# A change to a kernel

A Trainium2 kernel in raw Bass. Each change is traced through the code before it is run; then its result is given, and at the end why.

## The inputs

From the reference program:

~~~python
D_MODEL = 1024
BATCH = 1
SEQ = 512
DEPTH = 2
HEAD_DIM = 64
N_GROUPS = 4
GROUP_WIDTH = D_MODEL // N_GROUPS
D_MIX = N_GROUPS * GROUP_WIDTH
A_Q_HEADS = GROUP_WIDTH // HEAD_DIM
A_KV_HEADS = 2
D_Q_HEADS = GROUP_WIDTH // HEAD_DIM
D_KV_HEADS = 2
B_HEADS = GROUP_WIDTH // HEAD_DIM
C_HEADS = GROUP_WIDTH // HEAD_DIM
CONV_WIDTH = 3
WINDOW = 128
BLOCK = 128
GRID_W = 64
AXIS_DIM = HEAD_DIM // 2
ROPE_THETA = 10000.0
D_FF = 4 * D_MODEL
LN_EPS = 1e-5
RMS_EPS = 1e-6
DN_ALPHA = (2 * DEPTH) ** 0.25
DN_BETA = (8 * DEPTH) ** -0.25
NEG_INF = -1e30
SPLIT_SIZES = (
    A_Q_HEADS * HEAD_DIM, A_KV_HEADS * HEAD_DIM, A_KV_HEADS * HEAD_DIM,
    GROUP_WIDTH, GROUP_WIDTH, GROUP_WIDTH,
    GROUP_WIDTH,
    D_Q_HEADS * HEAD_DIM, D_KV_HEADS * HEAD_DIM, D_KV_HEADS * HEAD_DIM,
)
D_IN_PROJ = 2048
kernel_name = 'hymba_style_hybrid_encoder'
_drawn_inputs = setup_inputs
def setup_inputs(seed: int = 0) -> dict:
    key = jax.random.key(seed)
    ks = jax.random.split(key, 16)
    f32 = jnp.float32
    nrm = lambda k, shape: jax.random.normal(k, shape, dtype=f32)
    return {
        'x': nrm(ks[0], (BATCH, SEQ, D_MODEL)),
        'ln_in_g': 1.0 + 0.02 * nrm(ks[1], (D_MODEL,)),
        'ln_in_b': 0.02 * nrm(ks[2], (D_MODEL,)),
        'w_in': nrm(ks[3], (DEPTH, D_MODEL, D_IN_PROJ)) * D_MODEL ** -0.5,
        'conv_w': nrm(ks[4], (DEPTH, CONV_WIDTH, GROUP_WIDTH)) * CONV_WIDTH ** -0.5,
        'sink': 0.5 * nrm(ks[5], (DEPTH, A_Q_HEADS)),
        'qn_g': 1.0 + 0.02 * nrm(ks[6], (DEPTH, HEAD_DIM)),
        'kn_g': 1.0 + 0.02 * nrm(ks[7], (DEPTH, HEAD_DIM)),
        'grp_g': 1.0 + 0.02 * nrm(ks[8], (DEPTH, D_MIX)),
        'w_out': nrm(ks[9], (DEPTH, D_MIX, D_MODEL)) * (D_MIX ** -0.5) * DN_BETA,
        'ln1_g': 1.0 + 0.02 * nrm(ks[10], (DEPTH, D_MODEL)),
        'ln1_b': 0.02 * nrm(ks[11], (DEPTH, D_MODEL)),
        'w1': nrm(ks[12], (DEPTH, D_MODEL, D_FF)) * (D_MODEL ** -0.5) * DN_BETA,
        'w2': nrm(ks[13], (DEPTH, D_FF, D_MODEL)) * (D_FF ** -0.5) * DN_BETA,
        'ln2_g': 1.0 + 0.02 * nrm(ks[14], (DEPTH, D_MODEL)),
        'ln2_b': 0.02 * nrm(ks[15], (DEPTH, D_MODEL)),
    }
def setup_inputs(seed=0):
    import zlib
    import numpy as np
    out = dict(_drawn_inputs(seed))
    spreads = {}
    factors = {'sink': 8.0, 'qn_g': 8.0, 'kn_g': 8.0, 'grp_g': 5.751}
    for name, (base, spread) in spreads.items():
        noise = np.random.default_rng([zlib.crc32(name.encode()), seed]).standard_normal(out[name].shape)
        drawn = base * np.exp(spread * noise) if base else spread * noise
        out[name] = __import__('jax').numpy.asarray(drawn.astype(out[name].dtype))
    for name, factor in factors.items():
        out[name] = (out[name] * factor).astype(out[name].dtype)
    return out
~~~

## The kernel

This version passes the check below. Parts that the changes do not touch are left out, as marked.

~~~python
import math
from contextlib import ExitStack
import numpy as np
import concourse.bass as bass
from concourse import mybir
F32 = mybir.dt.float32
F32R = mybir.dt.float32r
ALU = mybir.AluOpType
ACT = mybir.ActivationFunctionType
AX_X = mybir.AxisListType.X
P = 128
D_MODEL = 1024
SEQ = 512
DEPTH = 2
HEAD_DIM = 64
GROUP = 256
D_FF = 4 * D_MODEL
# ... lines 18 to 21 left out
LN_EPS = 1e-5
RMS_EPS = 1e-6
ALPHA = (2 * DEPTH) ** 0.25
A_HEADS = 4
TOK = SEQ // P
KT = D_MODEL // P
BANK = 512
# ... lines 29 to 35 left out
CHUNKS = D_FF // D_MODEL
CHUNK_BLOCKS = 8
MLP0 = IN_BLOCKS + OUT_BLOCKS
BLOCKS = MLP0 + CHUNKS * CHUNK_BLOCKS
# ... lines 40 to 49 left out
CHUNK_ADDS = 14
LANDED = (MLP0 // RAW + 2 * CHUNKS, MLP0 // RAW + 3 * CHUNKS)
QK = GROUP + P
QK_HEADS = QK // HEAD_DIM
UNITS = 32
HALF = SEQ // 2 + 1
COL_CONV, COL_GRP, COL_HEADS, COL_SINK = 0, 6, 10, 14
N_COLS = 18
PER_LAYER = dict(
    w_hi=MLP0 + CHUNKS * CHUNK_OPERANDS, w_lo=MLP0 + CHUNKS * CHUNK_OPERANDS, w_sum=4 * CHUNKS, gained_hi=3, gained_lo=3, w_hi_part=2 * (PARTS - 1), w_lo_part=2 * (PARTS - 1), products=MLP_G0 + CHUNKS * CHUNK_G,
    turned=4 * TOK, h_hi=4 * TOK, h_lo=4 * TOK,
    stats=12, moments=6, row_sum=2, neg_mean=2, row_square=2, var_ready=8, rstd=8, centred=16, normed=16, rows=32,
    param=32,
    qk_gain=TOK, qk_square=TOK, dv_copied=TOK, qk_sum=TOK, qk_eps=TOK, qk_rstd=1, qk_unit=TOK,
    rope_cos=TOK, rope_sin=2 * TOK, qk_roped=2 * TOK, tk_copied=2 * TOK, aq_hi=4, aq_lo=4, bu_copied=2,
    conv_step=8, conv_out=2, group_square=4, square_added=2, square_sum=2,
    mix_hi=12, mix_lo=10, fourier_lo=2, square_mean=10, group_rstd=10,
    qk_turned=6, k_hi=4, k_lo=4, dq_copied=2, dq_hi=4, dq_lo=2, dq_moved=32, freq=2, freq_copied=2, mixed=2, sine_copied=2, folded=2, fourier_step=4, fourier_out=2,
    scores=UNITS, biased=16, row_max=UNITS, neg_max=UNITS, sink_exp=16, probs=UNITS, denom=4,
    inv_denom=8, head_out=8, out_square=8, mix_turned=8, prob_turned=UNITS, prob_copied=UNITS, attended=UNITS,
    added=4 * 8 + CHUNKS * CHUNK_ADDS, relu=32, hidden_square=32, hidden_sum=16 * CHUNKS, hidden_hi=12 * CHUNKS, hidden_lo=12 * CHUNKS,
# ... lines 71 to 81 left out
PAIRS = UNITS // 2
def pair(p):
    return [u for u in (2 * p, 2 * p + 1) if 0 <= u < UNITS]
# ... lines 85 to 107 left out
def build(nc, x_in, w_in, cols_in, rows_in, qk_gain_in, rope_in, dist_in, dft_in, head_dft_in, ident_first_in, out):
    ctx = ExitStack()
    with ctx:
# ... lines 111 to 116 left out
        def place(name, shape, dt=F32, at=None):
            size = 4 * math.prod(shape[1:])
            offset = top[0] if at is None else at
            t = nc.alloc_sbuf_tensor_at(name, list(shape), dt, offset=offset)
            if at is None:
                top[0] += (size + 31) // 32 * 32
                assert top[0] <= nc.sbuf_usable_end, (name, top[0])
            return t, offset
        x, _ = place("x", [P, TOK, D_MODEL])
        h_hi, at_hi = place("h_hi", [P, KT, SEQ], F32R)
        h_lo, at_lo = place("h_lo", [P, KT, SEQ], F32R)
        mix_hi, _ = place("mix_hi", [P, KT, SEQ], F32R, at=at_hi)
        mix_lo, _ = place("mix_lo", [P, KT, SEQ], F32R, at=at_lo)
        w_raw, _ = place("w_raw", [P, RAW, BLOCK])
        w_hi, _ = place("w_hi", [P, RING, BLOCK], F32R)
        w_lo, _ = place("w_lo", [P, RING, BLOCK], F32R)
        hid_hi, at_hid = place("hid_hi", [P, HALF_KT, 7, HALF_TOK], F32R)
        hid_lo, _ = place("hid_lo", [P, HALF_KT, 7, HALF_TOK], F32R)
# ... lines 135 to 145 left out
        ak_twice, _ = place("ak_twice", [P, TOK, GROUP], at=rest[0])
        dq = share("dq", [P, 2, SEQ])
        dq_lo, _ = place("dq_lo", [P, 2, SEQ], F32R, at=rest[0] - 4 * 2 * SEQ)
        dk_twice, _ = place("dk_twice", [P, TOK, GROUP], at=rest[0])
# ... lines 150 to 153 left out
        bz, _ = place("bz", [P, 2, SEQ], F32, at=at_bz)
        stage = share("stage", [P, STAGES, BANK])
        rest[0] = at_bz + 4 * 2 * SEQ
        head_out, _ = place("head_out", [P, 2, GROUP], F32, at=at_bz + 4 * SEQ)
        at_bo = rest[0]
        bo = share("bo", [P, 2, SEQ])
        dq_even, _ = place("dq_even", [P, 2, SEQ], F32R, at=at_bo)
        dk_hi, _ = place("dk_hi", [P, 2, SEQ], F32R, at=at_hid + 4 * TOK * (GROUP + P))
        co, _ = place("co", [P, 2, SEQ], F32, at=at_lo + 4 * 4 * SEQ)
        ak_hi, _ = place("ak_hi", [P, 2, SEQ], F32R, at=at_hi + 4 * 6 * SEQ)
        ak_lo, _ = place("ak_lo", [P, 2, SEQ], F32R, at=at_lo + 4 * 6 * SEQ)
        sqg, _ = place("sqg", [P, 2, SEQ], F32, at=at_y)
# ... lines 166 to 169 left out
        freq, _ = place("freq", [P, 2, BANK], F32, at=at_sqd)
        head_square, _ = place("head_square", [P, GROUP], F32, at=at_sqd)
        sine, _ = place("sine", [P, 2, SEQ - HALF], F32, at=at_sqd + 4 * 2 * BANK)
        rows, at_rows = place("rows", [P, 2 * D_MODEL])
        aq, _ = place("aq", [P, 2, 2, SEQ], F32R, at=at_rows)
        hid_sum, _ = place("hid_sum", [P, 4, HALF_TOK], F32, at=at_rows)
        qk_gain, _ = place("qk_gain", [P, QK])
        cols, _ = place("cols", [P, N_COLS])
        folded = share("folded", [P, TOK, GROUP])
        dist = share("dist", [P, 3 * P])
        dft, _ = place("dft", [P, TOK // 2, SEQ], F32, at=at_third)
        rope, _ = place("rope", [P, 2, TOK, HEAD_DIM], F32, at=at_third + 4 * (TOK // 2) * SEQ)
        head_dft, _ = place("head_dft", [P, 2, P], F32, at=at_third + 4 * ((TOK // 2) * SEQ + 2 * TOK * HEAD_DIM))
        ident_first, _ = place("ident_first", [P, P + 2 * KT])
        ident, first = ident_first[:, 0:P], ident_first[:, P:P + 2 * KT]
        ones, _ = place("ones", [P, 1])
        half_neg, _ = place("half_neg", [P, TOK * QK_HEADS])
        bn, _ = place("bn", [P, TOK, 2, 6])
        moments, _ = place("moments", [P, TOK, 2])
        row_sum, _ = place("row_sum", [P, 2])
        neg_mean, _ = place("neg_mean", [P, 2])
        row_square, _ = place("row_square", [P, 2])
        var_eps, _ = place("var_eps", [P, TOK])
        rstd, _ = place("rstd", [P, TOK])
        qk_ss, _ = place("qk_ss", [P, TOK, QK_HEADS])
        qk_r, _ = place("qk_r", [P, TOK, QK_HEADS])
        mean_sq, _ = place("mean_sq", [P, 4, TOK])
        group_r, _ = place("group_r", [P, 4, TOK])
        mx, _ = place("mx", [P, 2])
        neg_mx, _ = place("neg_mx", [P, 2])
        p_sum, _ = place("p_sum", [P, 2, 4])
        sink_e, _ = place("sink_e", [P, 2, 4])
        den, _ = place("den", [P, 2, 4])
        inv, _ = place("inv", [P, 2, 4])
        head_ss, _ = place("head_ss", [P, 2])
        bank = [ctx.enter_context(nc.psum_tensor(f"bank{i}", [P, BANK], F32)) for i in range(8)]
# ... lines 206 to 223 left out
        def wait(eng, l, name, n):
            eng.wait_ge(sems[name], at_(l, name, n))
# ... lines 226 to 244 left out
        def _(sp):
# ... lines 246 to 264 left out
            with sp.Fori(0, DEPTH) as l:
# ... lines 266 to 306 left out
                with sp.If(l < DEPTH - 1):
                    sp.wait_ge(sems["w_lo"], operand(l, CHUNKS - 1, T3 + 1))
                    sp.dma_start(w_raw[:, 1, :], w_in[bass.ds((l + 1) * BLOCKS + 1, 1)].rearrange("a p n -> p (a n)")).then_inc(w_landed[1], 16)
                    sp.wait_ge(sems["w_lo"], operand(l, CHUNKS - 1, B21 + 1))
                    sp.dma_start(w_third[:], w_in[bass.ds((l + 1) * BLOCKS, 1)].rearrange("a p n -> p (a n)")).then_inc(third_landed, 16)
            for t in range(TOK):
                for half in range(2):
                    sp.wait_ge(sems["normed"], DEPTH * PER_LAYER["normed"] + 2 * t + half + 1)
# ... lines 315 to 318 left out
        def _(pe):
# ... lines 320 to 325 left out
            def turn_half(l, which, t, half):
                wait(pe, l, "normed", 2 * TOK * which + 2 * t + half + 1)
                for c in range(4):
                    ct = 4 * half + c
                    last = pe.transpose(turn_bank(which, t, half)[:, c * P:(c + 1) * P], x[:, t, ct * P:(ct + 1) * P], ident)
                last.then_inc(sems["turned"], 1)
# ... lines 332 to 364 left out
            with pe.Fori(0, DEPTH) as l:
# ... lines 366 to 432 left out
                def scores(u):
# ... lines 434 to 440 left out
                    if u >= 2:
                        wait(pe, l, "probs", u - 1)
# ... lines 443 to 463 left out
                def side(k):
                    item = SIDE[k]
                    b = bank[6 + k % 2]
                    if k < 2:
                        wait(pe, l, "k_lo", 2 + k + 1)
                    else:
                        before = SIDE[k - 2][0]
                        if before == "s":
                            wait(pe, l, "square_mean", kind_before(k - 2, "s") + 1)
                        else:
                            wait(pe, l, "added", adds_before(k - 2) + 1)
                    if item[0] == "s":
                        g = item[1]
                        wait(pe, l, "square_added", g + 1)
                        for t in range(TOK):
                            last = pe.matmul(b[:, t:t + 1], sqg[:, 0, t * P:(t + 1) * P], ones[:], start=True, stop=True)
                        last.then_inc(sems["square_sum"], 1)
                    elif item[0] == "w":
                        _, g, t, n = item
                        if (t, n) == (0, 0):
                            block_ready(l, IN_BLOCKS + g)
                        if g == 0:
                            wait(pe, l, "mix_lo", 2)
                        elif g == 1:
                            wait(pe, l, "fourier_lo", 2)
                        else:
                            wait(pe, l, "mix_lo", 2 + 4 * (g - 2) + t + 1)
                        for j in range(2):
                            c = 2 * g + j
                            last = three(b[:], mix_hi[:, c, t * P:(t + 1) * P], mix_lo[:, c, t * P:(t + 1) * P],
                                         *w_cols(IN_BLOCKS + g, j, D_MODEL, n * BANK, BANK), j == 0, j == 1)
                        last.then_inc(sems["products"], 1)
                def turn_stream(t):
                    name, n = (("probs", UNITS), ("prob_copied", UNITS), ("mix_lo", 10), ("added", 32))[t]
                    wait(pe, l, name, n)
                    turn_half(l, 1, t, 0)
                    turn_half(l, 1, t, 1)
                for ct in range(2):
                    wait(pe, l, "freq_copied", ct + 1)
                    done = 0
# ... lines 504 to 508 left out
                side(0)
# ... lines 510 to 515 left out
                def turn_probs(u):
                    _, _, _, _, k0, k1 = unit(u)
                    wait(pe, l, "probs", u + 1)
                    if u >= 2:
                        wait(pe, l, "prob_copied", u - 1)
# ... lines 521 to 523 left out
                def take_values(u):
                    in_d, j, kv, qb, k0, k1 = unit(u)
                    wait(pe, l, "prob_copied", u + 1)
                    if u == 0:
                        wait(pe, l, "fourier_out", 2)
                    if u % 4 == 0 and u >= 8:
                        wait(pe, l, "mix_lo", 2 + u // 4 - 1)
# ... lines 531 to 537 left out
                for p in range(PAIRS):
# ... lines 539 to 541 left out
                    for k in sides_of(p):
                        side(k)
                    for u in pair(p - 2):
                        take_values(u)
                    if quad_turned_in(p) is not None:
                        turn_quad(quad_turned_in(p))
                    for u in pair(p - 1):
                        turn_probs(u)
                turn_stream(0)
                for u in pair(PAIRS - 2):
                    take_values(u)
                for u in pair(PAIRS - 1):
                    turn_probs(u)
                turn_quad(6)
                for u in pair(PAIRS - 1):
                    take_values(u)
                last_sides = list(sides_of(PAIRS))
                side(last_sides[0])
                turn_quad(7)
                side(last_sides[1])
                turn_stream(1)
                side(last_sides[2])
                side(last_sides[3])
# ... lines 565 to 576 left out
                def half_product(a, b, dst, t, kt, first):
                    q = slice(t * P, (t + 1) * P)
                    s_hi, s_lo = hid_hi[:, kt, a, q], hid_lo[:, kt, a, q]
                    m_hi, m_lo = w_cols(SLOT[b], kt, BANK, 0, BANK)
# ... lines 581 to 586 left out
                def halves(c, last_chunk):
                    def added(n):
                        pe.wait_ge(sems["added"], l * PER_LAYER["added"] + c * CHUNK_ADDS + (32 + n))
                    def hidden_ready(n):
                        pe.wait_ge(sems["hidden_lo"], l * 12 * CHUNKS + c * 12 + n)
# ... lines 592 to 635 left out
                def chunk(c, last_chunk):
                    for m in range(8):
                        if m in (2, 6, 7):
                            pe.wait_ge(sems["added"], l * PER_LAYER["added"] + c * CHUNK_ADDS + (32 - CHUNK_ADDS + {2: 10, 6: 13, 7: 14}[m]))
# ... lines 640 to 645 left out
        def _(act):
# ... lines 647 to 666 left out
            def split_in_chunk(l, c, i):
                if i in (T1, T2, T3, T4):
                    act.wait_ge(sems["w_sum"], l * (4 * CHUNKS) + c * 4 + ((T1, T2, T3, T4).index(i) + 1))
                elif i in (B22, B21):
                    act.wait_ge(third_landed, l * (48 * CHUNKS) + c * 48 + (16 if i == B22 else 32))
# ... lines 672 to 677 left out
            def split_of_next_chunk(l, c, i):
                if i == 0:
                    act.wait_ge(third_landed, l * (48 * CHUNKS) + c * 48 + 48)
# ... lines 681 to 700 left out
            for half in range(2):
                act.wait_ge(sems["centred"], 2 + half + 1)
                act.copy(rows[:, half * BANK:(half + 1) * BANK], first_row(0, half)[:]).then_inc(first_kept, 1)
            with act.Fori(0, DEPTH) as l:
# ... lines 705 to 742 left out
                def exponents(u):
# ... lines 744 to 748 left out
                    if in_d:
                        wait(act, l, "prob_turned", u - STAGES + 1)
                        act.activation(stage[:, u % STAGES, 0:n], bank[u % 2][:, 0:n], ACT.Exp, bias=bias,
                                       scale=HEAD_DIM ** -0.5, accum_out=p_sum[:, quad, i:i + 1]).then_inc(sems["probs"], 1)
                    else:
# ... lines 754 to 756 left out
                        act.activation(stage[:, u % STAGES, 0:n], stage[:, u % STAGES, 0:n], ACT.Exp, bias=bias,
                                       accum_out=p_sum[:, quad, i:i + 1]).then_inc(sems["probs"], 1)
# ... lines 759 to 803 left out
                def copy_turned(u):
# ... lines 805 to 808 left out
                    act.copy(pT[:, u % 2, 0:(k1 - k0) * P], bank[2 + u % 2][:, 0:(k1 - k0) * P]).then_inc(sems["prob_copied"], 1)
# ... lines 810 to 812 left out
                for p in range(PAIRS):
# ... lines 814 to 827 left out
                    if p in (2, 4):
                        j = p // 2 - 1
                        wait(act, l, "mix_lo", 2)
# ... lines 831 to 848 left out
                def chunk(c, last):
                    def squared(m):
                        act.wait_ge(sems["products"], l * PER_LAYER["products"] + c * CHUNK_G + (MLP_G0 + m + 1))
                        if m >= 2:
                            act.wait_ge(sems["hidden_hi"], l * (12 * CHUNKS) + c * 12 + 3 * (m // 2 - 1) + 2)
                            if m % 2 == 0:
                                act.wait_ge(sems["hidden_sum"], l * (16 * CHUNKS) + c * 16 + 4 * (m // 2))
                            else:
                                act.wait_ge(sems["hidden_lo"], l * (12 * CHUNKS) + c * 12 + 3 * (m // 2 - 1) + 2)
                        act.activation(y[:, m % 2, :], bank[m][:], ACT.Relu, scale=ALPHA ** -0.5).then_inc(sems["relu"], 1)
# ... lines 859 to 865 left out
                    def sums(i):
                        act.wait_ge(sems["hidden_sum"], l * (16 * CHUNKS) + c * 16 + 4 * (i + 1))
# ... lines 868 to 886 left out
                with act.Fori(0, CHUNKS - 1) as c:
                    chunk(c, False)
                chunk(CHUNKS - 1, True)
                def row_moments(t):
                    junk = y[:].rearrange("p a n -> p (a n)")
                    if t == 0:
                        wait(act, l, "hidden_lo", 12 * CHUNKS)
                    else:
                        wait(act, l, "row_square", t)
                    wait(act, l, "added", 32 + CHUNK_ADDS * (CHUNKS - 1) + 8 + t + 1)
                    act.activation(junk, x[:, t, :], ACT.Copy, accum_out=row_sum[:, t:t + 1]).then_inc(sems["row_sum"], 1)
                    wait(act, l, "row_sum", t + 1)
                    act.activation(neg_mean[:, t:t + 1], row_sum[:, t:t + 1], ACT.Copy, scale=-1.0 / D_MODEL).then_inc(sems["neg_mean"], 1)
                    wait(act, l, "neg_mean", t + 1)
                    act.activation(junk, x[:, t, :], ACT.Square, bias=neg_mean[:, t:t + 1], accum_out=row_square[:, t:t + 1])\
                       .then_inc(sems["row_square"], 1)
# ... lines 903 to 906 left out
                row_moments(0)
                with act.If(l < DEPTH - 1):
                    act.wait_ge(third_landed, (l + 1) * (48 * CHUNKS))
                    split_parts(0, w_third[:])
                row_moments(1)
                with act.If(l < DEPTH - 1):
                    act.wait_ge(w_landed[1], (l + 1) * (16 * LANDED[1]) + 16)
                    split_parts(1, w_raw[:, 1, :])
                    stream_high(l + 1, 0, 0, 0)
                    stream_high(l + 1, 0, 0, 1)
        @block.vector
        def _(dve):
            dve.memset(ones[:], 1.0).then_inc(const_set, 1)
            dve.memset(half_neg[:], -0.5).then_inc(const_set, 1)
            def split(l, b):
                wait(dve, l, "w_hi", b + 1)
                dve.tensor_tensor(w_lo[:, b % RING, :], w_raw[:, b % RAW, :], w_hi[:, b % RING, :].bitcast(F32),
                                  ALU.subtract).then_inc(sems["w_lo"], 1)
            def split_gained_half(l, b, j):
# ... lines 926 to 930 left out
                dve.scalar_tensor_tensor(out=w_lo[:, b % RING, c], in0=w_raw[:, b % RAW, c], scalar=cols[:, g:g + 1],
                                         in1=w_hi[:, b % RING, c].bitcast(F32), op0=ALU.mult, op1=ALU.subtract)\
# ... lines 933 to 937 left out
            def sum_weights(l, c, i):
# ... lines 939 to 944 left out
                elif i == T2:
                    dve.wait_ge(sems["w_lo"], operand(l, c, T1 + 1))
                    dve.wait_ge(third_landed, l * (48 * CHUNKS) + c * 48 + 16)
                elif i == T3:
                    dve.wait_ge(sems["w_sum"], l * (4 * CHUNKS) + c * 4 + 2)
                else:
                    dve.wait_ge(sems["w_lo"], operand(l, c, T2 + 1))
                    dve.wait_ge(third_landed, l * (48 * CHUNKS) + c * 48 + 32)
# ... lines 953 to 963 left out
            def row_stats(t, n):
                dve.bn_stats(bn[:, t, n, :], x[:, t, n * BANK:(n + 1) * BANK]).then_inc(sems["stats"], 1)
            def variance(t, stats_done, moments_done, eps=LN_EPS / ALPHA ** 2):
                counted = dve.to_reg(stats_done)
                dve.wait_ge(x_landed[t] if t else x_half_landed[1], 16)
                dve.wait_ge(sems["stats"], counted)
                dve.bn_aggr(moments[:, t, :], bn[:, t, :, :].rearrange("p a b -> p (a b)")).then_inc(sems["moments"], 1)
                dve.wait_ge(sems["moments"], moments_done)
                dve.tensor_scalar(var_eps[:, t:t + 1], moments[:, t, 1:2], eps, None, ALU.add).then_inc(sems["var_ready"], 1)
            def variance_of_squares(l, t):
                wait(dve, l, "row_square", t + 1)
                dve.tensor_scalar(var_eps[:, t:t + 1], row_square[:, t:t + 1], 1.0 / D_MODEL, LN_EPS / ALPHA ** 2, ALU.mult, ALU.add)\
                   .then_inc(sems["var_ready"], 1)
            def centre(k, t, moments_done=None):
                if moments_done is not None:
                    dve.wait_ge(sems["moments"], moments_done)
                dve.wait_ge(sems["rows"], 16 * k)
                for half in range(2):
                    c = slice(half * BANK, (half + 1) * BANK)
                    if moments_done is None:
                        dve.scalar_tensor_tensor(out=x[:, t, c], in0=x[:, t, c], scalar=neg_mean[:, t:t + 1], in1=rows[:, c],
                                                 op0=ALU.add, op1=ALU.mult).then_inc(sems["centred"], 1)
                    else:
                        dve.scalar_tensor_tensor(out=x[:, t, c], in0=x[:, t, c], scalar=moments[:, t, 0:1], in1=rows[:, c],
                                                 op0=ALU.subtract, op1=ALU.mult).then_inc(sems["centred"], 1)
            def scale(k, t):
                dve.wait_ge(sems["rstd"], 4 * k + (t + 1))
                for half in range(2):
                    dve.wait_ge(sems["centred"], 8 * k + (2 * t + half + 1))
                    c = slice(half * BANK, (half + 1) * BANK)
                    dve.scalar_tensor_tensor(out=x[:, t, c], in0=x[:, t, c], scalar=rstd[:, t:t + 1],
                                             in1=rows[:, D_MODEL + half * BANK:D_MODEL + (half + 1) * BANK],
                                             op0=ALU.mult, op1=ALU.add).then_inc(sems["normed"], 1)
            def first_of_layer(l, t):
                return l * 6 + (4 + t + 1)
            def normalise_first(l, t):
                centre(2 * l + 1, t, first_of_layer(l, t))
                scale(2 * l + 1, t)
            def low_half(l, which, t, half):
                wait(dve, l, "h_hi", 8 * which + 2 * t + half + 1)
                src, dst = turned_half(which, t, half)
                dve.tensor_tensor(h_lo[dst], src, h_hi[dst].bitcast(F32), ALU.subtract).then_inc(sems["h_lo"], 1)
            def stream_low(l, which, t):
                low_half(l, which, t, 0)
                low_half(l, which, t, 1)
            def input_stats(t):
# ... lines 1010 to 1012 left out
                variance(t, 2 * t + 2, t + 1, LN_EPS)
            def first_norm(t):
                def row(which, half):
# ... lines 1016 to 1019 left out
                    return rows[:, half * BANK:(half + 1) * BANK]
                halves = [slice(half * BANK, (half + 1) * BANK) for half in range(2)]
                dve.wait_ge(sems["moments"], t + 1)
                for half, c in enumerate(halves):
                    dve.scalar_tensor_tensor(out=x[:, t, c], in0=x[:, t, c], scalar=moments[:, t, 0:1], in1=row(0, half),
                                             op0=ALU.subtract, op1=ALU.mult).then_inc(sems["centred"], 1)
                dve.wait_ge(sems["rstd"], t + 1)
                for half, c in enumerate(halves):
                    dve.wait_ge(sems["centred"], 2 * t + half + 1)
                    dve.scalar_tensor_tensor(out=x[:, t, c], in0=x[:, t, c], scalar=rstd[:, t:t + 1], in1=row(1, half),
                                             op0=ALU.mult, op1=ALU.add).then_inc(sems["normed"], 1)
# ... lines 1031 to 1044 left out
            with dve.Fori(0, DEPTH) as l:
# ... lines 1046 to 1049 left out
                for t in range(TOK):
# ... lines 1051 to 1053 left out
                    dve.tensor_tensor(qkr[:, t, :], bank[t][:, 0:QK], qk_gain[:], ALU.mult).then_inc(sems["qk_gain"], 1)
# ... lines 1055 to 1063 left out
                for t in range(TOK):
                    heads = qkr[:, t, :].rearrange("p (h d) -> p h d", h=QK_HEADS)
                    dve.tensor_tensor(heads, heads, qk_r[:, t, :].unsqueeze(2).to_broadcast([P, QK_HEADS, HEAD_DIM]),
                                      ALU.mult).then_inc(sems["qk_unit"], 1)
                for t in range(TOK):
# ... lines 1069 to 1072 left out
                    dve.tensor_tensor(rope_a[:].rearrange("p (h d) -> p h d", h=QK_HEADS), heads,
                                      rope[:, 0:1, t, :].to_broadcast([P, QK_HEADS, HEAD_DIM]), ALU.mult).then_inc(sems["rope_cos"], 1)
# ... lines 1075 to 1077 left out
                    for f in range(2):
# ... lines 1079 to 1082 left out
                        dve.tensor_tensor(dst, src, for_heads, ALU.mult).then_inc(sems["rope_sin"], 1)
                    wait(dve, l, "rope_cos", t + 1)
                    wait(dve, l, "rope_sin", 2 * t + 2)
                    dve.tensor_tensor(qkr[:, t, 0:GROUP], rope_a[:, 0:GROUP], rope_b[:, 0:GROUP], ALU.add).then_inc(sems["qk_roped"], 1)
                    dve.tensor_tensor(dk_twice[:, t, :].rearrange("p (h c d) -> p h c d", h=2, c=2),
                                      twice(rope_a[:, GROUP:QK]), twice(rope_b[:, GROUP:QK]), ALU.add).then_inc(sems["qk_roped"], 1)
# ... lines 1089 to 1104 left out
                for j in range(2):
# ... lines 1106 to 1109 left out
                    dve.tensor_tensor(z, bank[4 + j][:], z, ALU.mult).then_inc(sems["conv_step"], 1)
                    wait(dve, l, "conv_step", 4 * j + 1)
                    dve.tensor_scalar(o, z, tap[1], None, ALU.mult).then_inc(sems["conv_step"], 1)
                    wait(dve, l, "conv_step", 4 * j + 2)
                    dve.scalar_tensor_tensor(out=o[:, 1:SEQ], in0=z[:, 0:SEQ - 1], scalar=tap[0], in1=o[:, 1:SEQ],
                                             op0=ALU.mult, op1=ALU.add).then_inc(sems["conv_step"], 1)
                    wait(dve, l, "conv_step", 4 * j + 3)
                    dve.scalar_tensor_tensor(out=o[:, 0:SEQ - 1], in0=z[:, 1:SEQ], scalar=tap[2], in1=o[:, 0:SEQ - 1],
                                             op0=ALU.mult, op1=ALU.add).then_inc(sems["conv_step"], 1)
                split_gained_half(l, 10, 0)
                split_gained_half(l, 10, 1)
                for j in range(2):
                    wait(dve, l, "products", 14 + j + 1)
                    wait(dve, l, "conv_step", 4 * j + 4)
                    dve.tensor_tensor(bo[:, j, :], bank[6 + j][:], bo[:, j, :], ALU.mult).then_inc(sems["conv_out"], 1)
# ... lines 1125 to 1128 left out
                def mix_low(g, j, src):
                    c = 2 * g + j
                    wait(dve, l, "mix_hi", c + 1)
                    dve.scalar_tensor_tensor(out=mix_lo[:, c, :], in0=src, scalar=cols[:, COL_GRP + c:COL_GRP + c + 1],
                                             in1=mix_hi[:, c, :].bitcast(F32), op0=ALU.mult, op1=ALU.subtract).then_inc(sems["mix_lo"], 1)
                def mean_square(dst, src, done):
                    dve.tensor_scalar(dst, src, ALPHA ** 2 / GROUP, ALPHA ** 2 * RMS_EPS, ALU.mult, ALU.add).then_inc(sems["square_mean"], 1)
                def scale_quad(q):
# ... lines 1137 to 1139 left out
                    if q < 4:
                        dve.tensor_tensor(den[:, b, :], p_sum[:, b, :], sink_e[:, b, :], ALU.add).then_inc(sems["denom"], 1)
# ... lines 1142 to 1148 left out
                    dve.tensor_tensor(head_out[:, b, :].rearrange("p (h d) -> p h d", h=4),
                                      bank[4 + b][:, 0:GROUP].rearrange("p (h d) -> p h d", h=4),
                                      inv[:, b, :].unsqueeze(2).to_broadcast([P, 4, HEAD_DIM]), ALU.mult).then_inc(sems["head_out"], 1)
                def mix_low_quad(q):
# ... lines 1153 to 1159 left out
                    dve.tensor_tensor(mix_lo[dst], src, mix_hi[dst].bitcast(F32), ALU.subtract).then_inc(sems["mix_lo"], 1)
                def row_maximum(u):
# ... lines 1162 to 1165 left out
                    if u >= 2:
                        wait(dve, l, "probs", u - 1)
                    if not in_d:
# ... lines 1169 to 1172 left out
                        dve.scalar_tensor_tensor(out=stage[:, u % STAGES, 0:n], in0=dist[:, d0:d0 + n], scalar=2.0 ** (-8.0 * (head + 1) / A_HEADS),
                                                 in1=bank[u % 2][:, 0:n], op0=ALU.mult, op1=ALU.add).then_inc(sems["biased"], 1)
# ... lines 1175 to 1177 left out
                        dve.tensor_scalar(neg_mx[:, sl], mx[:, sl], cols[:, COL_SINK + head:COL_SINK + head + 1], -1.0,
                                          ALU.max, ALU.mult).then_inc(sems["neg_max"], 1)
                    else:
                        dve.reduce_max(mx[:, sl], bank[u % 2][:, 0:n], AX_X).then_inc(sems["row_max"], 1)
                        wait(dve, l, "row_max", u + 1)
                        dve.tensor_scalar(neg_mx[:, sl], mx[:, sl], -HEAD_DIM ** -0.5, None, ALU.mult).then_inc(sems["neg_max"], 1)
                row_maximum(0)
                row_maximum(1)
                mix_low(0, 0, bo[:, 0, :])
                mix_low(0, 1, bo[:, 1, :])
                def side(k):
                    item = SIDE[k]
                    b = bank[6 + k % 2]
                    if item[0] == "s":
                        g = item[1]
                        wait(dve, l, "square_sum", g + 1)
                        mean_square(mean_sq[:, g, :], b[:, 0:TOK], g)
                    elif item[0] == "w":
                        _, g, t, n = item
                        wait(dve, l, "products", 16 + adds_before(k) + 1)
                        if n == 0:
                            wait(dve, l, "group_rstd", g + 1 if g < 2 else 2 + 4 * (g - 2) + t + 1)
                        if last_add(k):
                            wait(dve, l, "added", last_add(k))
                        xs = x[:, t, n * BANK:(n + 1) * BANK]
                        dve.scalar_tensor_tensor(out=xs, in0=b[:], scalar=group_r[:, g, t:t + 1], in1=xs, op0=ALU.mult, op1=ALU.add)\
                           .then_inc(sems["added"], 1)
                        if g == 3:
                            wait(dve, l, "added", adds_before(k) + 1)
                            row_stats(t, n)
                            if n == 1:
                                variance(t, l * 12 + (8 + 2 * t + 2), first_of_layer(l, t))
                for kv in range(2):
                    wait(dve, l, "k_hi", 2 + kv + 1)
                    dve.tensor_tensor(dk_lo[:, kv, :], bank[6 + kv][:], dk_hi[:, kv, :].bitcast(F32), ALU.subtract)\
                       .then_inc(sems["k_lo"], 1)
                side(0)
                for ct in range(2):
# ... lines 1216 to 1218 left out
                    dve.tensor_tensor(o[:, SEQ - 1:HALF - 1:-1], cosine[:, 1:HALF - 1], sine[:, ct, :], ALU.add).then_inc(sems["fourier_step"], 1)
                    dve.tensor_copy(o[:, 0:HALF:HALF - 1], cosine[:, 0:HALF:HALF - 1]).then_inc(sems["fourier_out"], 1)
                for p in range(PAIRS):
                    for u in pair(p):
                        if u >= 2:
                            row_maximum(u)
                        if u % 2 == 0:
                            for k in sides_of(p):
                                if SIDE[k][0] == "s":
                                    side(k)
                    for k in sides_of(p):
                        if SIDE[k][0] == "w":
                            side(k)
                    if quad_turned_in(p) is not None:
                        mix_low_quad(quad_turned_in(p))
                    if quad_scaled_in(p) is not None:
# ... lines 1235 to 1240 left out
                mix_low_quad(6)
                scale_quad(7)
                stream_low(l, 1, 0)
                last_sides = list(sides_of(PAIRS))
                side(last_sides[0])
                mix_low_quad(7)
                side(last_sides[1])
                stream_low(l, 1, 1)
                normalise_first(l, 2)
                side(last_sides[2])
                side(last_sides[3])
                stream_low(l, 1, 2)
                normalise_first(l, 3)
                wait(dve, l, "w_lo", 14)
                stream_low(l, 1, 3)
                def chunk(c, last):
                    quarter = {A11: y[:, 0, 0:HALF_TOK], A12: y[:, 1, 0:HALF_TOK], A22: y[:, 1, HALF_TOK:SEQ]}
                    a21 = y[:, 0, HALF_TOK:SEQ]
                    def hidden_high(n):
                        dve.wait_ge(sems["hidden_hi"], l * (12 * CHUNKS) + c * 12 + n)
# ... lines 1261 to 1264 left out
                    def other_quarters(i):
                        def sum_(dst, a, b, op, after):
                            if after is not None:
                                dve.wait_ge(sems["hidden_sum"], l * (16 * CHUNKS) + c * 16 + 4 * i + after)
                            dve.tensor_tensor(hid_sum[:, dst - S1, :], a, b, op).then_inc(sems["hidden_sum"], 1)
                        so_far = {k: hid_sum[:, k - S1, :] for k in (S1, S2)}
                        if i:
                            dve.wait_ge(sems["hidden_lo"], l * (12 * CHUNKS) + c * 12 + 3 * i)
                        dve.wait_ge(sems["hidden_square"], l * 32 + c * KT + 2 * i + 2)
                        sum_(S1, a21, quarter[A22], ALU.add, None)
# ... lines 1275 to 1283 left out
                    def add(n):
                        p, t = n // 2, n % 2
                        ready, dst, half, tile, before = ((1, 6, 0, 0, None), (3, 4, 1, 2, None), (5, 6, 1, 0, None), (7, 4, 1, 0, 4),
                                                          (9, 2, 0, 0, 0), (11, 6, 1, 2, 2), (13, 6, 0, 2, None))[p]
                        dve.wait_ge(sems["products"], l * PER_LAYER["products"] + c * CHUNK_G + (MLP_G0 + 8 + ready + t))
                        dve.wait_ge(sems["added"], l * PER_LAYER["added"] + c * CHUNK_ADDS + (32 if before is None else 32 + before + t + 1))
                        xs = x[:, tile + t, half * BANK:(half + 1) * BANK]
                        dve.tensor_tensor(xs, bank[dst + t][:], xs, ALU.add).then_inc(sems["added"], 1)
                    def stats_of(tile, half, after):
                        wait(dve, l, "added", 32 + CHUNK_ADDS * (CHUNKS - 1) + after + 1)
                        row_stats(tile, half)
                    def variance_of_stats(t):
                        variance(t, l * 12 + (16 + 2 * (t - 2) + 2), l * 6 + (8 + t - 1))
                    def low(*operands):
                        for i in operands:
                            split_in_chunk(l, c, i)
                    low(W2)
                    first_quarter(0)
                    other_quarters(0)
# ... lines 1303 to 1315 left out
                    add(0)
                    low(B22)
                    add(1)
                    add(2)
                    add(3)
# ... lines 1321 to 1323 left out
                    add(4)
                    add(5)
                    low(T4)
                    add(6)
                    add(7)
                    add(8)
                    add(9)
                    if not last:
                        add(10)
                        low(CHUNK_OPERANDS + W0)
                        add(11)
                        low(CHUNK_OPERANDS + W1)
                        add(12)
                        add(13)
                        return
                    k = 2 * l + 2
                    variance_of_squares(l, 0)
                    centre(k, 0)
                    scale(k, 0)
                    add(10)
                    stats_of(2, 1, 10)
                    variance_of_squares(l, 1)
                    centre(k, 1)
                    add(11)
                    scale(k, 1)
                    with dve.If(l < DEPTH - 1):
                        stream_low(l + 1, 0, 0)
                    add(12)
                    stats_of(2, 0, 12)
                    variance_of_stats(2)
                    with dve.If(l < DEPTH - 1):
                        for part in range(PARTS):
                            split_part(l + 1, 0, part)
                        stream_low(l + 1, 0, 1)
                    centre(k, 2, l * 6 + (8 + 1))
                    with dve.If(l < DEPTH - 1):
                        for part in range(PARTS):
                            split_part(l + 1, 1, part)
                    stats_of(3, 1, 11)
                    scale(k, 2)
                    add(13)
                    stats_of(3, 0, 13)
                    variance_of_stats(3)
                    centre(k, 3, l * 6 + (8 + 2))
                    with dve.If(l < DEPTH - 1):
                        stream_low(l + 1, 0, 2)
                    scale(k, 3)
                with dve.Fori(0, CHUNKS - 1) as c:
                    chunk(c, False)
                chunk(CHUNKS - 1, True)
        @block.gpsimd
        def _(pool):
# ... lines 1376 to 1378 left out
            def load_rows(k):
                pool.wait_ge(sems["normed"], 8 * k)
                pool.dma_start(rows[:], rows_in[bass.ds(k - 1, 1)].to_broadcast([P, 2 * D_MODEL])).then_inc(sems["rows"], 16)
            def power(dst, src, n):
                return pool.tensor_tensor(dst, src, half_neg[:, 0:n], ALU.pow)
            def layer_norm_rstd(k, t0=0, t1=TOK):
                for t in range(t0, t1):
                    pool.wait_ge(sems["var_ready"], 4 * k + (t + 1))
                    power(rstd[:, t:t + 1], var_eps[:, t:t + 1], 1).then_inc(sems["rstd"], 1)
# ... lines 1388 to 1414 left out
            with pool.Fori(0, DEPTH) as l:
# ... lines 1416 to 1418 left out
                for g in range(2):
                    wait(pool, l, "group_square", 2 * g + 2)
                    pool.tensor_tensor(sqg[:, 0, :], sqg[:, 0, :], sqg[:, 1, :], ALU.add).then_inc(sems["square_added"], 1)
# ... lines 1422 to 1448 left out
                        split_low(l, 13)
                layer_norm_rstd(2 * l + 1, TOK - 1)
                load_params(l + 1)
                wait(pool, l, "hidden_lo", 12 * CHUNKS)
                load_rows(2 * l + 2)
                layer_norm_rstd(2 * l + 2)
def lay_out(x, ln_in_g, ln_in_b, w_in, conv_w, sink, qn_g, kn_g, grp_g, w_out, ln1_g, ln1_b, w1, w2, ln2_g, ln2_b):
    a = {k: np.asarray(v) for k, v in dict(
        x=x, ln_in_g=ln_in_g, ln_in_b=ln_in_b, w_in=w_in, conv_w=conv_w, sink=sink, qn_g=qn_g, kn_g=kn_g, grp_g=grp_g,
        w_out=w_out, ln1_g=ln1_g, ln1_b=ln1_b, w1=w1, w2=w2, ln2_g=ln2_g, ln2_b=ln2_b).items()}
    lane = np.arange(HEAD_DIM)
    heads = np.concatenate([head_of(j, kv) * HEAD_DIM + lane for j in range(2) for kv in range(2)])
    order = dict(a_q=0, a_k=256, a_v=384, b_u=512, b_gate=768, c_gate=1024, c_u=1280, d_q=1536, d_k=1792, d_v=1920)
    def columns(name, n, perm=None):
        return order[name] + (np.arange(n) if perm is None else perm)
    def tiles(w, n_rows, width):
        return w.reshape(n_rows, P, width).transpose(1, 0, 2).reshape(P, n_rows * width)
    weights = np.zeros((DEPTH * BLOCKS + RAW, P, BLOCK), np.float32)
    cols = np.empty((DEPTH + 1, P, N_COLS), np.float32)
    for l in range(DEPTH + 1):
        m = min(l, DEPTH - 1)
# ... lines 1470 to 1474 left out
    for l in range(DEPTH):
# ... lines 1476 to 1479 left out
        for i, c in enumerate(token_major):
            for j in range(2):
                blocks[2 * i + j] = tiles(w[j * 512:(j + 1) * 512, c], 4, BANK)
# ... lines 1483 to 1496 left out
    rows = np.stack([np.concatenate([a[f"{n}_g"][l], a[f"{n}_b"][l]]) for l in range(DEPTH) for n in ("ln1", "ln2")])
# ... lines 1498 to 1536 left out
~~~

## The check

Each version is built for the chip and then run in the instruction-level simulator with its race detector on. The run must end, and the outputs must be finite and agree with the reference within bounds. A version can fail by a data race, a semaphore race, a deadlock, NaN or inf, wrong values, a read of memory that it has not written, or a refusal by the build. The simulator fills memory that was never written with NaN and refuses most reads of bytes that still belong to an earlier tile.

## Change 1, to the kernel above

~~~diff
--- before.py
+++ after.py
@@ -1452,6 +1452,7 @@
                 wait(pool, l, "hidden_lo", 12 * CHUNKS)
                 load_rows(2 * l + 2)
                 layer_norm_rstd(2 * l + 2)
+                pool.scalar_tensor_tensor(out=x[:, 0, 0:BANK], in0=x[:, 0, 0:BANK], scalar=rstd[:, 0:1], in1=rows[:, 0:BANK], op0=ALU.mult, op1=ALU.add)
 def lay_out(x, ln_in_g, ln_in_b, w_in, conv_w, sink, qn_g, kn_g, grp_g, w_out, ln1_g, ln1_b, w1, w2, ln2_g, ln2_b):
     a = {k: np.asarray(v) for k, v in dict(
         x=x, ln_in_g=ln_in_g, ln_in_b=ln_in_b, w_in=w_in, conv_w=conv_w, sink=sink, qn_g=qn_g, kn_g=kn_g, grp_g=grp_g,
~~~

### Trace

1. The diff has one hunk. It adds, as the last line of the `pool.Fori(0, DEPTH)` body, a `pool.scalar_tensor_tensor` with `out` and `in0` both `x[:, 0, 0:BANK]`. The scalar is `rstd[:, 0:1]`, `in1` is `rows[:, 0:BANK]`, and the ops are mult then add. It touches SBUF `x`, `rstd` and `rows`, with no wait before it and no `.then_inc`. No bank, shape or semaphore count changes.

2. Legality. `x`, `rstd` and `rows` are all placed in SBUF as F32, so the ban on GpSimd touching PSUM does not apply. Shapes: [128,512], [128,1], [128,512]. All three start at partition 0. The printed DVE code uses the same call form; the printed pool code uses only `tensor_tensor` and `dma_start`. The Trainium skill does not say that GpSimd lacks this operation, so a refusal has no printed support, though it is not excluded.

3. What stands ahead of the line on pool? `layer_norm_rstd(2 * l + 2)` runs t = 0..3, each with `pool.wait_ge(sems["var_ready"], 4 * k + (t + 1))`. For l=0, k=2, the waits are 9, 10, 11, 12. The last observed event is var_ready 12, the DVE increment from `variance_of_stats(3)`.

4. Does that put the new line behind DVE's own write of `x[:, 0, 0:512]`? In the last `chunk`, DVE issues `centre(k, 0)` and `scale(k, 0)` long before `variance_of_stats(3)`. `variance` increments var_ready only after several later DVE instructions. The skill's PSUM page gives VectorE a strict FIFO queue, so the `scale(k, 0)` write probably precedes the pool access. This is therefore not the firmest conflict.

5. Is `rstd[:, 0:1]` ready? Pool's own `power` for t=0 wrote it four instructions earlier. No wait on `sems["rstd"]` stands before the new read. The GPSIMD page warns that consecutive Pool instructions are no barrier between cores, but each core here reads only the partitions that it wrote. It is a weaker suspicion, left open.

6. Who reads `x[:, 0, 0:512]` afterwards? On PE, `turn_half(l, which, t, half)` waits only `wait(pe, l, "normed", 2 * TOK * which + 2 * t + half + 1)`, then transposes `x[:, t, ct * P:(ct + 1) * P]`. With l=1, which=0, t=0, half=0, that means `normed` 1 past the per-layer base, for columns 0..511 of tile 0. The `normed` increments come from DVE's `scale`, here `scale(2, 0)`, issued after rstd 9. Nothing from the new pool instruction reaches that wait, since it increments nothing.

7. Could the order hold by timing? `scale(2, 0)` runs right after pool's t=0 power, and PE may transpose tile 0 once its `normed` count arrives. DVE then goes on through `add(10)`, `stats_of`, `variance_of_squares(l, 1)` and so on up to var_ready 12. Only then can pool issue the new line. PE may read before, during or after the write. No semaphore orders the read before the write or the write before the read.

8. Last trip, l=1, k=4. Pool waits var_ready 17..20, then rewrites `x[:, 0, 0:512]`. SP waits `sems["normed"]` at `DEPTH * PER_LAYER["normed"] + 2 * t + half + 1`, which is 32+1 = 33 for t=0, half=0. The DMA lines that follow are left out, but the wait is tied to DVE's `normed` alone. The store of the tile is meant to start there, and pool's write has no edge to it.

9. What of `rows`? `aq` is placed `at=at_rows`, over the first 8 KiB, and is rewritten during layer 1. `hid_sum` shares the address too. The new read of `rows[:, 0:BANK]` signals nothing, so those later writes are not held behind it either. The exact writers of `aq` are in left-out lines.

10. Values. `x` tile 0 is already normalised, so the extra multiply by `rstd` and add of the gain row would alter it wherever a reader sees it late. Those values stay finite but are wrong.

11. Weighing. A value error depends on whether a reader runs after the write; the absent order holds on every schedule, at the first PE transpose of layer 1 against pool's write at the end of layer 0. The race detector works on that missing order, so it should speak before any comparison of outputs. Refusal of the operation on GpSimd stays a smaller possibility. The forecast is a data race on `x[:, 0, 0:BANK]`.

Verdict before the run: it fails with a data race (chance of passing: 2 in 100).

### Result

The version was refused by the build.

~~~text
ValueError: I-6836: Engine Pool is invalid for TensorScalarPtr instruction. Must be DVE. A scalar_tensor_tensor runs only on the Vector engine (DVE), and the compiler refuses the program. Use nc.vector.scalar_tensor_tensor
  line 1535, in kernel: build(nc, *args, out)
  line 1374, in build: @block.gpsimd
  line 1455, in _: pool.scalar_tensor_tensor(out=x[:, 0, 0:BANK], in0=x[:, 0, 0:BANK], scalar=rstd[:, 0:1], in1=rows[:, 0:BANK], op0=ALU.mult, op1=ALU.add)
~~~

## Trying a fix

The message refuses `pool.scalar_tensor_tensor` at line 1455, the one added line: as TensorScalarPtr it must run on DVE. Line 1374 only enters the Pool block, line 1535 only calls `build`. The printed Pool compute calls are `tensor_tensor`, so Pool can multiply by a broadcast `rstd`, then add. Placement must change too: `scale(k, 0)` has already scaled this half and `normed` has released its readers. A repair on Pool can replace that DVE half, add the bias at `rows[:, D_MODEL:D_MODEL + BANK]` (the gain at 0 was used in `centre`), and raise `normed` itself. DVE must wait for 8k + 1 before half 1. Moving the line to DVE would satisfy the message, but scale twice. No other printed Pool line uses this call.

~~~diff
--- before.py
+++ after.py
@@ -204,4 +204,5 @@
         head_ss, _ = place("head_ss", [P, 2])
         bank = [ctx.enter_context(nc.psum_tensor(f"bank{i}", [P, BANK], F32)) for i in range(8)]
+        pool_scaled = ctx.enter_context(nc.semaphore())
         x_landed = [sem(f"x_landed{t}") for t in range(TOK)]
         x_half_landed = [sem(f"x_half_landed{n}") for n in range(2)]
@@ -987,7 +988,10 @@
                         dve.scalar_tensor_tensor(out=x[:, t, c], in0=x[:, t, c], scalar=moments[:, t, 0:1], in1=rows[:, c],
                                                  op0=ALU.subtract, op1=ALU.mult).then_inc(sems["centred"], 1)
-            def scale(k, t):
+            def scale(k, t, on_pool=False):
                 dve.wait_ge(sems["rstd"], 4 * k + (t + 1))
                 for half in range(2):
+                    if on_pool and half == 0:
+                        dve.wait_ge(sems["normed"], 8 * k + 1)
+                        continue
                     dve.wait_ge(sems["centred"], 8 * k + (2 * t + half + 1))
                     c = slice(half * BANK, (half + 1) * BANK)
@@ -1340,5 +1344,5 @@
                     variance_of_squares(l, 0)
                     centre(k, 0)
-                    scale(k, 0)
+                    scale(k, 0, True)
                     add(10)
                     stats_of(2, 1, 10)
@@ -1452,6 +1456,11 @@
                 wait(pool, l, "hidden_lo", 12 * CHUNKS)
                 load_rows(2 * l + 2)
-                layer_norm_rstd(2 * l + 2)
-                pool.scalar_tensor_tensor(out=x[:, 0, 0:BANK], in0=x[:, 0, 0:BANK], scalar=rstd[:, 0:1], in1=rows[:, 0:BANK], op0=ALU.mult, op1=ALU.add)
+                layer_norm_rstd(2 * l + 2, 0, 1)
+                pool.wait_ge(sems["rstd"], 4 * (2 * l + 2) + 1)
+                pool.wait_ge(sems["centred"], 8 * (2 * l + 2) + 1)
+                pool.tensor_tensor(x[:, 0, 0:BANK], x[:, 0, 0:BANK], rstd[:, 0:1].to_broadcast([P, BANK]), ALU.mult).then_inc(pool_scaled, 1)
+                pool.wait_ge(pool_scaled, l + 1)
+                pool.tensor_tensor(x[:, 0, 0:BANK], x[:, 0, 0:BANK], rows[:, D_MODEL:D_MODEL + BANK], ALU.add).then_inc(sems["normed"], 1)
+                layer_norm_rstd(2 * l + 2, 1)
 def lay_out(x, ln_in_g, ln_in_b, w_in, conv_w, sink, qn_g, kn_g, grp_g, w_out, ln1_g, ln1_b, w1, w2, ln2_g, ln2_b):
     a = {k: np.asarray(v) for k, v in dict(
~~~

Pool now issues only `tensor_tensor`, and each half is scaled once. `normed` keeps eight increments per norm: Pool gives 8k + 1 after `load_rows` waited for 8k, and DVE gives the rest after waiting for Pool's. Readers therefore stay ordered by their old waits. The wait on `centred` follows `centre`, so no cycle forms. The risks are the extra semaphore, registers for the added counts, and a left-out reader ordered behind DVE alone; these look small. Chance of passing: 80 in 100.

The patched version passed the check.

The run confirms that the build accepts the two `tensor_tensor` calls and that the counts hold in the check; the patched version was not run on a chip. The patch cures the fault: two `tensor_tensor` calls stand in place of the refused one, and Pool scales half 0 once, in place of DVE. It gives up the single mult-and-add call and the gain row as addend, and DVE now waits for Pool before half 1.

## Why change 1 failed

The rule comes from the message: the builder accepts this call on the Vector engine alone. The refusal falls while the `@block.gpsimd` body is being built, so no semaphore order, value or race is examined. Before the change the printed code met the rule, since it issued `scalar_tensor_tensor` only from `dve`, while Pool's arithmetic, as in `power` and the `sqg` addition, used `tensor_tensor`.

On a chip. The build refuses this version, so no program exists and nothing reaches a chip.

The trace in hindsight. Step 2 went wrong. It noted that "the printed pool code uses only `tensor_tensor` and `dma_start`", yet held that a refusal "has no printed support", and step 11 ranked it below the race. The printed code gave a hint: every other printed `scalar_tensor_tensor` is issued by `dve`, and `power` on pool applies its pow through `tensor_tensor` against the constant tile `half_neg`. That is suggestive, not proof; the rule itself is first stated by the message. A build refusal precedes any run, so it should have been weighed first.

Step 7 is also likely wrong that no semaphore orders the layer-1 transposes of tile 0 against pool's write at the end of layer 0, and step 11 rests its forecast on that. In the last chunk of layer 0, `stream_low(l + 1, 0, 0)` on DVE waits for layer 1's `h_hi`, which ACT likely makes from those transposes in `stream_high` (its body is left out). DVE passes that wait before `variance_of_stats(3)` raises `var_ready` to 12, the count that pool awaits, so the transposes read the tile before pool writes it.

The missing order in step 8, against the output store, has no such chain in the printed code, since no printed wait ahead of pool's write is for the store. That conflict was never run. In the patched version Pool's write itself raises `normed` to the 33 that SP awaits, so the store that follows that wait, whose lines are left out, is ordered after it.

Step 9 goes too far in saying that the later `hid_sum` writes of the `rows` bytes are not held behind the new read. In layer 1 Pool raises `square_added` after that read in its queue, PE waits for it before it raises `square_sum`, and DVE waits for `square_sum` before it reaches its `hid_sum` writes.

To carry over. When a change adds a compute call on an engine that issues that call nowhere else in the kernel, check first whether the builder accepts the instruction on that engine; here `scalar_tensor_tensor` is accepted only on the Vector engine. Weigh that before any question of ordering, because a build refusal comes before the race detector runs.
